# A change to a kernel

A Trainium2 kernel in raw Bass. Each change is traced through the code before it is run; then its result is given, and at the end why.

## The inputs

From the reference program:

~~~python
D_MODEL = 1024
BATCH = 1
SEQ = 128
DEPTH = 2
DEC_BATCH = 1
DEC_SEQ = 256
PAST_LEN = 128
GRID_W = 64
HEAD_DIM = 64
D_ATT = D_MODEL // 2
D_CMLP = D_MODEL // 4
D_CONV = D_MODEL - D_ATT - D_CMLP
D_MIX = D_ATT + D_CMLP + D_CONV
H_ATT = D_ATT // HEAD_DIM
H_CMLP = D_CMLP // HEAD_DIM
CHUNK = 128
CONV_W = 3
NA_KH = 8
NA_KW = 16
NA_QB = 16
NA_KB = 32
D_IN = 3 * D_ATT + 2 * D_CMLP + 3 * D_CONV
D_FF = 2816
N_EXPERTS = 8
TOP_K = 2
N_MOD = 6
EPS = 1e-6
NEG_INF = -1e30
N_DENSE = (DEPTH + 1) // 2
N_MOE = DEPTH // 2
kernel_name = "hybrid_natten_gmlp_shortconv_dit_step"
_drawn_inputs = setup_inputs
def setup_inputs(seed: int = 0) -> dict:
    key = jax.random.key(seed)
    ks = jax.random.split(key, 24)
    nrm = lambda k, shape, s: jax.random.normal(k, shape, jnp.float32) * s
    cache_shape = (DEC_BATCH, DEPTH, PAST_LEN, H_ATT, HEAD_DIM)
    return {
        'x_prompt': nrm(ks[0], (BATCH, SEQ, D_MODEL), 1.0),
        'x_sample': nrm(ks[1], (DEC_BATCH, DEC_SEQ, D_MODEL), 1.0),
        'cache_k': nrm(ks[2], cache_shape, 1.0),
        'cache_v': nrm(ks[3], cache_shape, 1.0),
        'c': nrm(ks[4], (DEC_BATCH, D_MODEL), 1.0),
        'c_ctx': nrm(ks[5], (D_MODEL,), 1.0),
        'w_ada': nrm(ks[6], (DEPTH, D_MODEL, N_MOD * D_MODEL), 0.5 * D_MODEL ** -0.5),
        'b_ada': nrm(ks[7], (DEPTH, N_MOD * D_MODEL), 0.01),
        'norm_g': 1.0 + nrm(ks[8], (DEPTH, 4, D_MODEL), 0.01),
        'w_in': nrm(ks[9], (DEPTH, D_MODEL, D_IN), D_MODEL ** -0.5),
        'w_out': nrm(ks[10], (DEPTH, D_MIX, D_MODEL), D_MIX ** -0.5),
        'rpb': nrm(ks[11], (DEPTH, H_ATT, 2 * NA_KH - 1, 2 * NA_KW - 1), 0.1),
        'g_v': 1.0 + nrm(ks[12], (DEPTH, D_CMLP), 0.01),
        'w_s': nrm(ks[13], (DEPTH, H_CMLP, CHUNK, CHUNK), CHUNK ** -0.5),
        'b_s': 1.0 + nrm(ks[14], (DEPTH, H_CMLP, CHUNK), 0.01),
        'w_conv': nrm(ks[15], (DEPTH, D_CONV, CONV_W), CONV_W ** -0.5),
        'w_ffn_gu': nrm(ks[16], (N_DENSE, D_MODEL, 2 * D_FF), D_MODEL ** -0.5),
        'w_ffn_d': nrm(ks[17], (N_DENSE, D_FF, D_MODEL), D_FF ** -0.5),
        'w_router': nrm(ks[18], (N_MOE, D_MODEL, N_EXPERTS), D_MODEL ** -0.5),
        'w_moe_gu': nrm(ks[19], (N_MOE, N_EXPERTS, D_MODEL, 2 * D_FF), D_MODEL ** -0.5),
        'w_moe_d': nrm(ks[20], (N_MOE, N_EXPERTS, D_FF, D_MODEL), D_FF ** -0.5),
    }
def setup_inputs(seed=0):
    import zlib
    import numpy as np
    out = dict(_drawn_inputs(seed))
    spreads = {}
    factors = {'rpb': 200.0,
     'g_v': 141.561,
     'b_s': 200.0,
     'cache_k': 8.0,
     'cache_v': 5.527,
     'norm_g': 2.875}
    for name, (base, spread) in spreads.items():
        noise = np.random.default_rng([zlib.crc32(name.encode()), seed]).standard_normal(out[name].shape)
        drawn = base * np.exp(spread * noise) if base else spread * noise
        out[name] = __import__('jax').numpy.asarray(drawn.astype(out[name].dtype))
    for name, factor in factors.items():
        out[name] = (out[name] * factor).astype(out[name].dtype)
    return out
~~~

## The kernel

This version passes the check below. Parts that the changes do not touch are left out, as marked.

~~~python
from contextlib import ExitStack
import concourse.bass as bass
from concourse import mybir
F32 = mybir.dt.float32
F32R = mybir.dt.float32r
I32 = mybir.dt.int32
U32 = mybir.dt.uint32
ALU = mybir.AluOpType
ACT = mybir.ActivationFunctionType
AX_X = mybir.AxisListType.X
P = 128
NT = 3
D = 1024
KT = D // P
DEPTH = 2
HD = 64
NH = 8
# ... lines 18 to 20 left out
OU = 3 * D_ATT
OVM = OU + D_CM
OB = OVM + D_CM
OC = OB + D_CV
OH = OC + D_CV
D_FF = 2816
FK = D_FF // P
NE = 8
N_MOD = 6
EPS = 1e-6
NEG = -1e30
GW = 64
KH, KW = 8, 16
NDR = 6
# ... lines 35 to 41 stand in the diff
SPL = 3
ADA_B = N_MOD * D // 512
WIN_B = 6
N_ADA, N_WIN, N_WOUT = 2 * ADA_B, 11, 4
GU_B = D_FF // 256
LAST_BLOCK = D_FF // 512
N_GU, N_WD = 2 * GU_B, FK // 2
N_FFN = N_GU + N_WD
HEAD = 4
MIXER = 10
WIN_SEQ = [6, 7, 0, 1, 2, 3, 4, 5, 10, 8, 9]
ADA_AFTER = [{p: [HEAD + p] for p in range(MIXER - HEAD)}, {1: [MIXER], 2: [MIXER + 1]}]
ADA_IN_FFN = [(0, i) for i in range(MIXER, ADA_B)] + [(1, i) for i in range(MIXER)]
ADA_IN_GU = {b + 1: pair for b, pair in enumerate(ADA_IN_FFN[:GU_B - 1])}
ADA_IN_WD = {2 * i + 1: pair for i, pair in enumerate(ADA_IN_FFN[GU_B - 1:])}
# ... lines 57 to 77 left out
STREAM = stream()
PLACE = {c: n for n, c in enumerate(STREAM)}
N_ROWS = 2 * NT * P
HALVED = [n for n, chunk in enumerate(STREAM) if chunk[0] != "ada"]
NTH = {n: m for m, n in enumerate(HALVED)}
# ... lines 83 to 88 left out
def build(nc, x_prompt, x_sample, cache_k, cache_v, c, c_ctx, w_ada, b_ada, norm_g, w_in, w_out, rpb,
          g_v, w_s, b_s, w_conv, w_ffn_gu, w_ffn_d, w_router, w_moe_gu, w_moe_d,
          y_prompt, y_sample, new_k, new_v, h_rows, y_rows, rpb_rows):
    with ExitStack() as ctx:
# ... lines 93 to 98 left out
        raw = [sb(f"raw{i}", [P, CHUNK]) for i in range(RING)]
# ... lines 100 to 103 left out
        rows = nc.sbuf_base + -nc.sbuf_base % 32
        xlo = sb("xlo", [P, KT, NT * P], F32R)
        assert nc.sbuf_base == rows + 4 * KT * NT * P
        xsum = nc.alloc_sbuf_tensor_at("xsum", [P, KT, NT * P], F32, offset=rows)
# ... lines 108 to 111 left out
        ident = sb("ident", [P, P])
# ... lines 113 to 149 left out
        ws = at("ws", 68608, [P, 4, P])
# ... lines 151 to 159 left out
        hsum = at("hsum", 33792, [P, FK, NT * P])
        pg = at("pg", 67584, [P, NT, 256])
        gated = pg[:, :, :].rearrange("p t n -> p (t n)")
# ... lines 163 to 175 left out
        cnt = at("cnt", 75616, [P, NE])
# ... lines 177 to 196 left out
        before = at("before", 76416, [P, P])
        pad = at("pad", 82240, [P, 2 * KW])
        ps = ctx.enter_context(nc.psum_tensor("ps", [P, 8, 512], F32))
# ... lines 200 to 203 left out
        s_raw = [sem(f"s_raw{i}") for i in range(RING)]
        s_hi = sem("s_hi")
        s_lo = sem("s_lo")
        s_pe = sem("s_pe")
# ... lines 208 to 260 left out
        s_sg = sem("s_sg")
        s_pm = sem("s_pm")
        s_ht = sem("s_ht")
        s_hhi = sem("s_hhi")
        s_hlo = sem("s_hlo")
# ... lines 266 to 275 left out
        s_more = sem("s_more")
        s_morea = sem("s_morea")
        s_mored = sem("s_mored")
# ... lines 279 to 282 left out
        s_glo = sem("s_glo")
# ... lines 284 to 286 left out
        s_scat = sem("s_scat")
        s_hxz = sem("s_hxz")
        s_hx = sem("s_hx")
        s_ye = sem("s_ye")
        s_yst = sem("s_yst")
# ... lines 292 to 298 left out
        s_rest = sem("s_rest")
# ... lines 300 to 319 left out
        def chunk_src(n):
            def rows(w, k):
# ... lines 322 to 333 left out
            if kind == "exp":
                if j < LAST_BLOCK * 4:
                    part = j % 4
# ... lines 337 to 367 left out
        N_REST = N_FFN - 2
# ... lines 369 to 371 left out
        GATHER_AT = {4: 0, 6: 1}
        TURN_AT = {4 * b + 5: b for b in range(LAST_BLOCK)}
        def units(b):
            return min(2 * b + 2, GU_B)
        def ktiles(b):
            return 4 if b < LAST_BLOCK else 2
        def block_width(b):
            return 512 if b < LAST_BLOCK else 256
        def gate_done(b):
            return 4 * b + 1
        def up_done(b):
            return 4 * b + 3 if b < LAST_BLOCK else 4 * b + 1
        def turn_steps(T, b):
            n = {1: 4, 2: 2, 3: 1}[T]
            out = []
            for i in range(0, ktiles(b), n):
                bank = 6 + b % 2 if T == 1 else 6 + i // n % 2
                out.append((bank, range(4 * b + i, 4 * b + min(i + n, ktiles(b)))))
            return out
        def up_bank(T, t, b):
# ... lines 392 to 397 stand in the diff
            return ps[:, 6 + i, :].rearrange("p (k n) -> p k n", k=4)
        class Chain:
            def __init__(self, eng, s):
                self.eng, self.s, self.n = eng, s, 0
            def __call__(self, ins):
                self.n += 1
                ins.then_inc(self.s, 1)
                self.eng.wait_ge(self.s, self.n)
        def tiles_of(eng, e):
            return eng.value_load(ntile[0:1, e:e + 1], min_val=1, max_val=len(SHAPES))
        def by_tiles(eng, name, part):
            entry = nc.cur_bb
            kinds = range(1, len(SHAPES) + 1)
            def label(kind, e):
                return f"{name}_{kind}_{e}" if e < NE else f"{name}_over"
# ... lines 413 to 432 left out
        def _(sp):
            def load(n):
                if n >= RING:
                    sp.wait_ge(s_pe, n - RING + 1)
                src, k = chunk_src(n)
                for to, of in zip(raw_parts(n % RING, k), src):
                    sp.dma_start(to, of).then_inc(s_raw[n % RING], 16)
# ... lines 440 to 452 left out
        def _(pool):
# ... lines 454 to 514 left out
            for l in range(DEPTH):
                if l:
# ... lines 517 to 526 left out
                    pool.wait_ge(s_pe, PLACE["ffn", 0, N_FFN - 1] + 1)
# ... lines 528 to 539 left out
                pool.dma_start(ws[:, :, :], w_s[l].rearrange("h p q -> p h q")).then_inc(s_ld[l][1], 16)
# ... lines 541 to 572 left out
            for t in range(NT):
                for k in range(2):
                    pool.indirect_dma_start(out=h_rows[:, :],
                                            out_offset=bass.IndirectOffsetOnAxis(ap=idx[:, k, t:t + 1], axis=0),
                                            in_=f[:, t, :], in_offset=None).then_inc(s_scat, 16)
# ... lines 578 to 580 left out
            pool.wait_ge(s_scat, 16 * 2 * NT)
# ... lines 582 to 586 left out
            def near_rows():
                pool.wait_ge(s_near_idx, 1)
                pool.wait_ge(s_yst, 16 * NT * (NE - 1))
                pool.wait_ge(s_ga, KT * NE)
                pool.wait_ge(s_more, KT * NE)
                for k in range(2):
                    if k:
                        pool.wait_ge(s_pe, PLACE["exp", NE - 1, N_GU - 1] + 1)
# ... lines 595 to 600 left out
            for e in range(NE):
                if e == NE - 1:
                    near_rows()
                pool.wait_ge(s_ye, NT * (e + 1))
                for i in range(NT):
                    pool.indirect_dma_start(out=y_rows[:, :],
                                            out_offset=bass.IndirectOffsetOnAxis(ap=lidx[:, e, i:i + 1], axis=0),
                                            in_=f[:, i, :], in_offset=None,
                                            bounds_check=N_ROWS - 1, oob_is_err=False).then_inc(s_yst, 16)
                if e + 2 < NE:
                    pool.wait_ge(s_ga, KT * (e + 2))
                    pool.wait_ge(s_more, KT * (e + 2))
                    rows_of(e + 2)
            pool.wait_ge(s_yst, 16 * NT * NE)
# ... lines 615 to 619 left out
        def _(act):
            chain = Chain(act, s_ac)
            state = {"n": 0}
            def split(n):
                m = NTH[n]
                act.wait_ge(s_raw[n % RING], 32 * (n // RING + 1))
                if m >= SPL:
                    act.wait_ge(s_pe, HALVED[m - SPL] + 1)
                act.activation(whi[m % SPL][:, :], raw[n % RING][:, :], ACT.Copy).then_inc(s_hi, 1)
            def upto(n):
                while state["n"] <= min(n, len(STREAM) - 1):
                    if state["n"] in NTH:
                        split(state["n"])
                    state["n"] += 1
# ... lines 634 to 659 left out
            def residual(s, l, half):
                r = 5 * l + 2 + 2 * half
                flat = hf[:, :, :].rearrange("p a n -> p (a n)")
                for t in range(NT):
# ... lines 664 to 666 left out
                    else:
                        if t < NT - 1:
                            act.wait_ge(s_y, 2 * s + t + 1)
                        else:
                            last = ("wout", l, N_WOUT - 1) if half == 0 else ("ffn", 0, N_FFN - 1)
                            act.wait_ge(s_pe, PLACE[last] + 1)
# ... lines 673 to 676 left out
            def near_sum(t):
                act.wait_ge(s_near[0][t], 16)
                act.wait_ge(s_near_idx, 1)
                act.activation(hx[:, t, :], hx[:, t, :], ACT.Copy, scale=near_gates[:, 0, t:t + 1]
                               ).then_inc(s_near_a, 1)
# ... lines 682 to 690 left out
            act.activation(sil[:, :, :], sil[:, :, :], ACT.Silu).then_inc(s_sil, 1)
            def gate_up(at, n1):
                def hi(b):
                    for i in range(2):
                        act.wait_ge(s_ht, 2 * b + i + 1)
                        act.activation(hhi[:, 2 * b + i, :], ps[:, 6 + i, 0:NT * P], ACT.Copy).then_inc(s_hhi, 1)
                for b in range(GU_B):
                    upto(at(2 * b + 3))
                    act.wait_ge(s_pe, at(2 * b + 1) + 1)
                    if b:
                        act.wait_ge(s_ht, 2 * b)
                    for t in range(NT):
                        ins = act.activation(pg[:, t, :], ps[:, 2 * t + b % 2, 0:256], ACT.Silu)
                    ins.then_inc(s_sg, 1)
                    if b:
                        hi(b - 1)
                upto(n1)
                hi(GU_B - 1)
            def picked(i):
                act.wait_ge(s_ga, 4 * i + 4)
                act.activation(xhi[:, 4 * i:4 * i + 4, 0:P], ps[:, 6 + i, :].rearrange("p (k n) -> p k n", k=4), ACT.Copy
                               ).then_inc(s_ghi, 4)
            def more(T, quarter, e):
                if T == 1:
                    return act.sem_inc(s_morea, KT)
                w = P * (T - 1)
                for kt in range(KT):
                    act.wait_ge(s_more, KT * e + kt + 1)
                    act.activation(xhi[:, kt, P:P + w], ps[:, 6 + kt % 2, 0:w], ACT.Copy).then_inc(s_morea, 1)
# ... lines 720 to 726 stand in the diff
                    if b:
                        act.wait_ge(s_ht, FK * k + 4 * b)
                    elif T > 1 and e:
                        act.wait_ge(s_yst, 16 * NT * e)
                    elif T > 1:
                        act.wait_ge(s_scat, 16 * 2 * NT)
                    for t in range(T):
                        ins = act.activation(gated_part(T, t, b), ps[:, t, 0:block_width(b)], ACT.Silu)
                    if quarter:
                        w = rest_width(b)
                        ins = act.activation(gated[:, REST_AT:REST_AT + w], ps[:, 2 + b % 2, 0:w], ACT.Silu)
                    ins.then_inc(s_sg, units(b) - units(b - 1) if b else 2)
                def hi(b):
                    for bank, kts in turn_steps(T, b):
                        act.wait_ge(s_ht, FK * k + kts.stop)
                        act.activation(hhi[:, kts.start:kts.stop, 0:P * T],
                                       ps[:, bank, 0:P * T * len(kts)].rearrange("p (k n) -> p k n", k=len(kts)),
                                       ACT.Copy).then_inc(s_hhi, len(kts))
                state["n"] = n0 + 2
# ... lines 746 to 759 left out
                if e == 0:
                    act.wait_ge(s_scat, 16 * 2 * NT)
                else:
                    act.wait_ge(s_yst, 16 * NT * e)
                if T + quarter < NT:
                    act.sem_inc(s_ye, NT - T - quarter)
                act.wait_ge(s_pe, n0 + N_FFN)
                for t in reversed(range(T)):
                    b = 2 * (NT - 1 - t)
                    act.activation(f[:, t, :], ps[:, b:b + 2, :].rearrange("p a n -> p (a n)"), ACT.Copy
                                   ).then_inc(s_ye, 1)
            def turned_qk(l, i):
# ... lines 772 to 779 left out
                act.activation(dst, src, ACT.Copy).then_inc(s_qka, 1)
            def exp(l, u):
# ... lines 782 to 790 left out
            def pt_copy(l, u):
# ... lines 792 to 798 left out
                act.activation(dst, src, ACT.Copy).then_inc(s_ptc, 1)
            def mixed(l, kt):
                act.wait_ge(s_mt, KT * l + kt + 1)
                act.activation(xhi[:, kt, :], ps[:, MIXED_BANK[kt], 0:384], ACT.Copy).then_inc(s_mhi, 1)
            def win(l):
                k = 0
                for p, w in enumerate(WIN_SEQ):
# ... lines 806 to 808 left out
                    for t in range(NT):
# ... lines 810 to 812 left out
                        if last:
                            if t < NT - 1:
                                act.wait_ge(s_win, 2 * WIN_B * l + 2 * k + t + 1)
                            else:
                                act.wait_ge(s_pe, n + 1)
# ... lines 818 to 868 left out
            for i in range(6):
                act.wait_ge(s_bt, i + 1)
                t, h = divmod(i, 2)
                act.activation(f[:, t, 512 * h:512 * h + 512], ps[:, 6 + i % 2, :], ACT.Copy).then_inc(s_btc, 1)
# ... lines 873 to 885 left out
        def _(dve):
            chain = Chain(dve, s_dv)
            state = {"n": 0}
            def split(n, rest=0):
                dve.wait_ge(s_hi, NTH[n] + 1)
                if rest:
                    dve.wait_ge(s_rest, rest)
                dve.tensor_tensor(wlo[n % RING][:, :], raw[n % RING][:, :], whi[NTH[n] % SPL][:, :].bitcast(F32),
                                  ALU.subtract).then_inc(s_lo, 1)
            def upto(n, e=None):
                while state["n"] <= min(n, len(STREAM) - 1):
                    if state["n"] in NTH:
                        c = None if e is None else state["n"] - PLACE["exp", e, 0]
                        split(state["n"], N_REST * e + c - 1 if c is not None and 2 <= c < N_FFN else 0)
                    state["n"] += 1
# ... lines 901 to 906 left out
            def ada(l, i):
                n = PLACE["ada", l, 2 * i + 1]
                dve.wait_ge(s_pe, n + 1)
# ... lines 910 to 914 left out
                if mod in (2, 5):
# ... lines 916 to 920 left out
                    dve.tensor_tensor(gate, gate, st[:, 1, 512 * h:512 * h + 512], ALU.mult).then_inc(s_modr, 1)
# ... lines 922 to 936 left out
            def scaled(s, l, half):
# ... lines 938 to 940 left out
                for t in range(NT):
                    inverse_rms(r, t)
                    dve.tensor_scalar(f[:, t, :], x[:, t, :], rs[:, r, t:t + 1], None, ALU.mult).then_inc(s_xn, 1)
# ... lines 944 to 962 left out
            def residual(s, l, half, tiles=range(NT)):
                r = 5 * l + 2 + 2 * half
                for t in tiles:
# ... lines 966 to 977 left out
                    dve.tensor_tensor(x[:, t, :], x[:, t, :], z1, ALU.add).then_inc(s_xr, 1)
            dve.memset(pad[:, :], 0.0).then_inc(s_padz, 1)
            dve.wait_ge(s_pad, 16 * DEPTH)
            rows = 7 * NH * DEPTH
# ... lines 982 to 985 left out
            def gate_up(at, n1, middle):
                def lo(b):
                    for i in range(2):
                        dve.wait_ge(s_hhi, 2 * b + i + 1)
                        dve.tensor_tensor(hlo[:, 2 * b + i, :], ps[:, 6 + i, 0:NT * P], hhi[:, 2 * b + i, :].bitcast(F32),
                                          ALU.subtract).then_inc(s_hlo, 1)
                for b in range(GU_B):
# ... lines 993 to 995 left out
                    dve.wait_ge(s_sg, b + 1)
                    for t in range(NT):
                        ins = dve.tensor_tensor(pg[:, t, :], pg[:, t, :], ps[:, 2 * t + b % 2, 256:512], ALU.mult)
                    ins.then_inc(s_pm, 1)
# ... lines 1000 to 1003 left out
            def picked(i):
                k = slice(4 * i, 4 * i + 4)
                dve.wait_ge(s_ghi, 4 * i + 4)
                dve.tensor_tensor(xlo[:, k, 0:P], ps[:, 6 + i, :].rearrange("p (k n) -> p k n", k=4),
                                  xhi[:, k, 0:P].bitcast(F32), ALU.subtract).then_inc(s_glo, 4)
            def more(T, quarter, e):
                if quarter:
                    dve.wait_ge(s_more, KT * (e + 1))
                    dve.tensor_copy(xsum[:, :, P:P + QUARTER],
                                    ps[:, 7, 0:KT * QUARTER].rearrange("p (k n) -> p k n", k=KT)).then_inc(s_mored, KT)
                    return
                if T == 1:
                    dve.sem_inc(s_mored, KT)
                    return
                w = P * (T - 1)
                for kt in range(KT):
                    dve.wait_ge(s_morea, KT * e + kt + 1)
                    dve.tensor_tensor(xlo[:, kt, P:P + w], ps[:, 6 + kt % 2, 0:w], xhi[:, kt, P:P + w].bitcast(F32),
                                      ALU.subtract).then_inc(s_mored, 1)
            def gathered(e, i):
                k = slice(4 * i, 4 * i + 4)
                dve.wait_ge(s_ghi, KT * e + 4 * i + 4)
                dve.tensor_tensor(xlo[:, k, 0:P], gathered_banks(i), xhi[:, k, 0:P].bitcast(F32), ALU.subtract
                                  ).then_inc(s_glo, 4)
            def near_choices():
                for k, h in enumerate((hot, hot1)):
                    dve.tensor_copy(is_last[:, k, :], h[:, :, NE - 1])
                    ins = dve.tensor_scalar(last_f[:, k, :], h[:, :, NE - 1], float(-(1 << 20)), float(1 << 20),
                                            ALU.mult, ALU.add)
                chain(ins)
                chain(dve.tensor_tensor(last_f[:, :, :], last_f[:, :, :], wsum[:, :, :], ALU.add))
                chain(dve.tensor_tensor(last_f[:, 0, :], last_f[:, 0, :], last_f[:, 1, :], ALU.min))
                dve.tensor_copy(last_idx[:, :], last_f[:, 0, :])
                dve.scalar_tensor_tensor(out=near[:, :, :], in0=is_last[:, :, :], scalar=float(1 << 20),
                                         in1=wsum[:, :, :], op0=ALU.mult, op1=ALU.add)
                chain(dve.tensor_tensor(is_last[:, :, :], is_last[:, :, :], gates[:, :, :], ALU.mult))
                dve.tensor_tensor(last_gate[:, :], is_last[:, 0, :], is_last[:, 1, :], ALU.add)
                dve.tensor_tensor(near_gates[:, :, :], gates[:, :, :], is_last[:, :, :], ALU.subtract
                                  ).then_inc(s_near_idx, 1)
            def near_sum(t):
                dve.wait_ge(s_near[1][t], 16)
                dve.wait_ge(s_near_a, t + 1)
# ... lines 1046 to 1052 stand in the diff
                    dve.wait_ge(s_sg, GU_B * k + units(b))
                    dve.wait_ge(s_pe, n0 + up_done(b) + 1)
                    for t in range(T):
                        bank, o = up_bank(T, t, b)
                        g = gated_part(T, t, b)
                        ins = dve.tensor_tensor(g, g, ps[:, bank, o:o + block_width(b)], ALU.mult)
                    if quarter:
                        w = rest_width(b)
                        g = gated[:, REST_AT:REST_AT + w]
                        ins = dve.tensor_tensor(g, g, ps[:, 2 + b % 2, w:2 * w], ALU.mult)
                    ins.then_inc(s_pm, units(b) - units(b - 1) if b else 2)
                def lo(b):
                    for bank, kts in turn_steps(T, b):
                        dve.wait_ge(s_hhi, FK * k + kts.stop)
                        ins = dve.tensor_tensor(hlo[:, kts.start:kts.stop, 0:P * T],
# ... lines 1068 to 1073 left out
                        ins.then_inc(s_hlo, len(kts))
# ... lines 1075 to 1095 left out
                if quarter:
                    if e == 0:
                        dve.wait_ge(s_scat, 16 * 2 * NT)
                    else:
                        dve.wait_ge(s_yst, 16 * NT * e)
                    dve.wait_ge(s_ye, NT * e + 1)
                    dve.wait_ge(s_pe, n0 + N_FFN)
# ... lines 1103 to 1105 left out
                    ins.then_inc(s_ye, 1)
# ... lines 1107 to 1118 left out
            def masked_bias(l):
                dve.wait_ge(s_ld[l][0], 16 * 2 * NH)
                dve.wait_ge(s_const, N_CONST)
                dve.tensor_tensor(bias[:, :, :].rearrange("p h (m k) -> p (h m) k", k=GW),
                                  bias[:, :, :].rearrange("p h (m k) -> p (h m) k", k=GW),
                                  win_mask[:, :].rearrange("p (a k) -> p a k", a=1).to_broadcast([P, NH * NDR, GW]),
                                  ALU.add).then_inc(s_bias, 1)
            def soft(l, u):
# ... lines 1127 to 1143 left out
                dve.tensor_scalar(nm[:, s, 1, :], nm[:, s, 0, :], -1.0, None, ALU.mult).then_inc(s_sm, 1)
            def out(l, u):
# ... lines 1146 to 1149 left out
                dve.tensor_tensor(pr[:, t, 64 * h:64 * h + 128].rearrange("p (a d) -> p a d", a=2),
                                  ps[:, 7, 0:128].rearrange("p (a d) -> p a d", a=2),
                                  rden[:, s, :].rearrange("p (a d) -> p a d", d=1).to_broadcast([P, 2, HD]),
                                  ALU.mult).then_inc(s_o, 1)
            def own_out(l):
                dve.wait_ge(s_pv, NU * l + N_OWN)
                chain(dve.reciprocal(rden[:, 0:N_OWN, :], den[:, 0:N_OWN, :]))
                dve.tensor_tensor(pr[:, 0, 0:D_ATT].rearrange("p (a d) -> p a d", d=HD),
# ... lines 1158 to 1160 left out
                                  ALU.mult).then_inc(s_o, N_OWN)
# ... lines 1162 to 1180 left out
            def convolve(l):
# ... lines 1182 to 1193 left out
                dve.tensor_tensor(yb, yb, yc, ALU.mult).then_inc(s_cvd, 1)
# ... lines 1195 to 1277 left out
            chain(dve.tensor_tensor(hot1[:, :, :], places, ixf[:, :, 1:2].to_broadcast([P, NT, NE]), ALU.is_equal))
            chain(dve.tensor_tensor(first[:, :, :], places, ixf[:, :, 0:1].to_broadcast([P, NT, NE]), ALU.is_gt))
            chain(dve.tensor_tensor(late[:, :, :].rearrange("p e t -> p (e t)").rearrange("p (t e) -> p t e", e=NE),
                                    places, ixf[:, :, 1:2].to_broadcast([P, NT, NE]), ALU.is_gt))
            dve.tensor_tensor(by_expert[:, 0], first[:, :, :],
                              late[:, :, :].rearrange("p e t -> p (e t)").rearrange("p (t e) -> p t e", e=NE), ALU.add)
            dve.tensor_tensor(by_expert[:, 2], hot[:, :, :], hot1[:, :, :], ALU.add).then_inc(s_hot, 1)
            dve.wait_ge(s_rte, 1)
            chain(dve.tensor_scalar(ge[:, :, 2], ge[:, :, 1], 1.0, None, ALU.add))
            chain(dve.reciprocal(gates[:, 0, :], ge[:, :, 2]))
            chain(dve.tensor_tensor(gates[:, 1, :], ge[:, :, 1], gates[:, 0, :], ALU.mult))
            upto(PLACE["exp", 0, 0] + 1)
            dve.wait_ge(s_pos, 1)
            off = ps[:, 3, NE:2 * NE]
            dve.tensor_copy(start[:, :], off)
# ... lines 1293 to 1299 stand in the diff
            dve.tensor_tensor(ntile[:, :], cnt[:, :], lg[:, 0, :], ALU.add).then_inc(s_nt, 1)
            dve.wait_ge(s_cols, 1)
            for t in range(NT):
                dve.tensor_scalar(pick[:, t, :], columns_of[:, :], rt[:, 0, 1, t:t + 1], rt[:, 0, 2, t:t + 1],
                                  ALU.is_equal, ALU.mult).then_inc(s_pick, 1)
            dve.tensor_tensor(where[:, 0, :, :], hot[:, :, :], by_expert[:, 1], ALU.mult)
            chain(dve.tensor_tensor(where[:, 1, :, :], hot1[:, :, :], by_expert[:, 1], ALU.mult))
            chain(dve.tensor_reduce(wsum[:, :, :], where[:, :, :, :], AX_X, ALU.add))
            dve.tensor_copy(idx[:, :, :], wsum[:, :, :]).then_inc(s_idx, 1)
            dve.wait_ge(s_slot, 1)
            chain(dve.tensor_tensor(late[:, :, :], slots[:, :, :],
                                    ps[:, 3, 0:NE].rearrange("p (e i) -> p e i", i=1).to_broadcast([P, NE, NT]),
                                    ALU.is_ge))
            chain(dve.scalar_tensor_tensor(out=late[:, :, :], in0=late[:, :, :], scalar=float(1 << 20),
                                           in1=slots[:, :, :], op0=ALU.mult, op1=ALU.add))
            dve.tensor_tensor(lidx[:, :, :], late[:, :, :],
                              start[:, :].rearrange("p (e i) -> p e i", i=1).to_broadcast([P, NE, NT]), ALU.add
# ... lines 1317 to 1322 left out
            for t in range(NT):
                dve.wait_ge(s_yl[t], 16)
                dve.wait_ge(s_near_d, t + 1)
                dve.scalar_tensor_tensor(out=y_last[:, t, :], in0=y_last[:, t, :], scalar=last_gate[:, t:t + 1],
                                         in1=hx[:, t, :], op0=ALU.mult, op1=ALU.add).then_inc(s_yc, 1)
# ... lines 1328 to 1331 left out
        def _(pe):
            def pe_done(ins):
                ins.then_inc(s_pe, 1)
# ... lines 1335 to 1338 left out
            def halves(n, k):
                return (whi[NTH[n] % SPL][:, :].rearrange("p (k n) -> p k n", k=k),
                        wlo[n % RING][:, :].rearrange("p (k n) -> p k n", k=k))
# ... lines 1342 to 1356 left out
            def ada(l, i):
# ... lines 1358 to 1366 left out
                for h in range(2):
                    n = PLACE["ada", l, 2 * i + h]
                    pe.wait_ge(s_raw[n % RING], 32 * (n // RING + 1))
# ... lines 1370 to 1528 left out
            def win(l):
                k = 0
                for p, w in enumerate(WIN_SEQ):
                    b, h = (w // 2, w % 2) if w < 10 else (5, 0)
                    width, kk = (512, 4) if b < 5 else (256, 8)
# ... lines 1534 to 1536 left out
                    pe.wait_ge(s_lo, NTH[n] + 1)
# ... lines 1538 to 1600 left out
            def wout(l):
                def wait(q):
                    pe.wait_ge(s_lo, NTH[PLACE["wout", l, q]] + 1)
# ... lines 1604 to 1622 left out
                down(NT, xhi, xlo, lambda q: PLACE["wout", l, q], KT, wait, s_y, between, first=steps, before=before)
# ... lines 1624 to 1630 left out
            def last_gates():
                pe.wait_ge(s_ye, NT * NE)
# ... lines 1633 to 1637 left out
            def turn(b):
                pe.wait_ge(s_pm, b + 1)
                for i in range(2):
                    if b:
                        pe.wait_ge(s_hlo, 2 * (b - 1) + i + 1)
                    for t in range(NT):
                        ins = pe.transpose(ps[:, 6 + i, P * t:P * t + P], pg[:, t, P * i:P * i + P], ident[:, :])
                    ins.then_inc(s_ht, 1)
            def gate_up(at, ready, middle, banks_free):
                for b in range(GU_B):
                    if b >= 2:
                        pe.wait_ge(s_pm, b - 1)
                    for h in range(2):
                        pe.wait_ge(s_lo, NTH[at(2 * b + h)] + 1)
# ... lines 1652 to 1666 left out
            def project(between):
                def place(q):
                    return PLACE["ffn", 0, N_GU + q]
                def wait(q):
                    pe.wait_ge(s_lo, NTH[place(q)] + 1)
                    pe.wait_ge(s_hlo, 2 * q + 2)
# ... lines 1673 to 1676 left out
                def even_banks():
                    pe.wait_ge(s_pm, GU_B)
                down(NT, hhi, hlo, place, FK, wait, s_y, then, even_banks)
            def dense():
                def middle(b):
                    if b in ADA_IN_GU:
                        if b >= 2:
                            pe.wait_ge(s_hlo, 2 * (b - 1))
# ... lines 1685 to 1690 left out
                def between(q):
                    if q in ADA_IN_WD:
                        if q == min(ADA_IN_WD):
                            pe.wait_ge(s_hlo, 2 * GU_B)
# ... lines 1695 to 1715 left out
            def more(T, quarter, e):
                if T + quarter == 1:
                    pe.sem_inc(s_more, KT)
                    return
                pe.wait_ge(s_glo, KT * (e + 1))
                for kt in range(KT):
                    rows = slice(P * kt, P * kt + P)
                    if quarter:
                        out = ps[:, 7, QUARTER * kt:QUARTER * kt + QUARTER]
                        if e:
                            ins = pe.transpose(out, hx[0:QUARTER, 1, rows], ident[0:QUARTER, 0:QUARTER])
                    else:
                        if kt >= 2:
                            pe.wait_ge(s_mored, KT * e + kt - 1)
                        out = ps[:, 6 + kt % 2, 0:P * (T - 1)]
                        for t in range(1, T) if e else ():
                            ins = pe.transpose(out[:, P * (t - 1):P * t], hx[:, t, rows], ident[:, :])
                    if e == 0:
                        w = QUARTER if quarter else P * (T - 1)
                        for t in range(NT):
                            ins = pe.matmul(out, f[:, t, rows], pick[:, t, P:P + w], start=(t == 0), stop=(t == NT - 1))
                    ins.then_inc(s_more, 1)
            def gathered(e, i):
                if i == 0:
                    pe.wait_ge(s_hx, 16 * NT * e)
                for k in range(4):
# ... lines 1742 to 1748 stand in the diff
                    steps = turn_steps(T, b)
                    for bank, kts in steps:
                        if T == 1 and b >= 2:
                            pe.wait_ge(s_hlo, FK * k + 4 * (b - 1))
                        elif T == 2 and b:
                            pe.wait_ge(s_hlo, FK * k + 4 * b)
                        elif T == 3 and kts.start >= 2:
                            pe.wait_ge(s_hlo, FK * k + kts.start - 1)
                        for i, kt in enumerate(kts):
                            o = P * (kt - 4 * b)
                            for t in range(T):
                                ins = pe.transpose(ps[:, bank, P * (T * i + t):P * (T * i + t) + P],
                                                   gated_part(T, t, b)[:, o:o + P], ident[:, :])
                        if not quarter:
                            ins.then_inc(s_ht, len(kts))
                    if not quarter:
                        return
                    if b:
                        pe.wait_ge(s_hlo, FK * k + 4 * b)
                    w = rest_width(b)
                    left = gated[:, REST_AT:REST_AT + w]
                    if w == P:
                        ins = pe.transpose(ps[:, REST_TURN[b], 0:P], left, ident[:, :])
                    else:
                        for r in range(2):
                            ins = pe.matmul(ps[64 * r:64 * r + 64, REST_TURN[b], 0:2 * QUARTER]
                                            .rearrange("p (i n) -> p i n", i=2), left,
                                            ident[:, :].rearrange("p (i r n) -> p i r n", i=2, r=2)[:, :, r, :],
                                            start=True, stop=True)
                    ins.then_inc(s_ht, ktiles(b))
                def rest_gate_up(c, weights):
                    b, part = divmod(c, 4)
# ... lines 1781 to 1793 left out
                def rest_split(c):
                    if c == 0:
                        pe.wait_ge(s_mored, KT * (e + 1))
                        if e:
                            pe.wait_ge(s_ye, NT * e)
                    pe.wait_ge(s_lo, NTH[n0 + c] + 1)
                    return rest_gate_up(c, [v.bitcast(F32) for v in halves(n0 + c, 4)])
                def rest(c):
# ... lines 1802 to 1804 left out
                    pe.wait_ge(s_raw[n % RING], 32 * (n // RING + 1))
                    if c < N_GU:
                        b = c // 4
                        if c % 4 == 0 and b >= 2:
                            pe.wait_ge(s_pm, GU_B * k + units(b - 2))
                        ins = rest_gate_up(c, [raw[n % RING][:, :].rearrange("p (k n) -> p k n", k=4)])
                    else:
                        q = c - N_GU
                        if q == 0:
                            pe.wait_ge(s_pm, GU_B * k + units(LAST_BLOCK - 1))
                        pe.wait_ge(s_hlo, FK * k + 2 * q + 2)
# ... lines 1816 to 1822 left out
                    ins.then_inc(s_rest, 1)
                def gate_up_chunk(c):
                    b, part = divmod(c, 4)
                    if c == 0:
                        pe.wait_ge(s_glo, KT * (e + 1))
                        if T > 1:
                            pe.wait_ge(s_mored, KT * (e + 1))
                        if e:
                            pe.wait_ge(s_ye, NT * e if T > 1 else NT * (e - 1) + 1)
                    elif c == 2 and e:
                        pe.wait_ge(s_ye, NT * e)
                    elif part == 0:
                        pe.wait_ge(s_sg, GU_B * k + units(b - 1))
                    elif part == 2:
                        pe.wait_ge(s_pm, GU_B * k + units(b - 1))
                    pe.wait_ge(s_lo, NTH[n0 + c] + 1)
                    hi, lo = halves(n0 + c, 4)
                    for t in range(T):
                        for kk in range(4):
                            kt = 4 * (part % 2) + kk
                            ins = three(ps[:, t if part < 2 else T + t, :], xhi[:, kt, P * t:P * t + P],
                                        xlo[:, kt, P * t:P * t + P], hi[:, kk, :], lo[:, kk, :], kt == 0, kt == KT - 1)
                    return ins
                def wait(q):
                    n = n0 + N_GU + q
                    if q == 0 and e:
                        pe.wait_ge(s_ye, NT * e)
                    if q == 0 and T > 1:
                        pe.wait_ge(s_pm, GU_B * (k + 1))
                    if q == 0 and quarter:
                        pe.wait_ge(s_hlo, FK * k + 16)
                    pe.wait_ge(s_lo, NTH[n] + 1)
                    pe.wait_ge(s_hlo, FK * k + 2 * q + 2)
                def between(q):
# ... lines 1857 to 1861 left out
                    if e < NE - 1 and q in GATHER_AT:
                        if q == min(GATHER_AT):
                            pe.wait_ge(s_hlo, FK * (k + 1))
# ... lines 1865 to 1877 left out
                down(T, hhi, hlo, lambda q: PLACE["exp", e, N_GU + q], FK, wait, None, between,
                     bank=lambda t: 2 * (NT - 1 - t))
                if not quarter:
                    pe.sem_inc(s_rest, N_REST)
# ... lines 1882 to 1941 left out
~~~

## The check

Each version is built for the chip and then run in the instruction-level simulator with its race detector on. The run must end, and the outputs must be finite and agree with the reference within bounds. A version can fail by a data race, a semaphore race, a deadlock, NaN or inf, wrong values, a read of memory that it has not written, or a refusal by the build. The simulator fills memory that was never written with NaN and refuses most reads of bytes that still belong to an earlier tile.

## Change 1, to the kernel above

~~~diff
--- before.py
+++ after.py
@@ -35,7 +35,8 @@
 ROWS = 4
 SCALE = HD ** -0.5
 QUARTER = P // 4
-SHAPES = [(1, 0), (1, 1), (2, 0), (3, 0)]
+HALF = P // 2
+SHAPES = [(0, 0), (1, 0), (1, 1), (2, 0), (3, 0)]
 CHUNK = 2048
 RING = 6
 X_AFTER = 5
@@ -392,6 +393,14 @@
             return (T + t, 0) if b < LAST_BLOCK else (t, 256)
         def gated_part(T, t, b):
             return gated[:, 0:block_width(b)] if T == 1 else f[:, t, 0:block_width(b)]
+        DOWN_BANK = 4
+        def half_gated(b):
+            return gated[:, 256 * (b % 2):256 * (b % 2) + block_width(b) // 2]
+        def half_gate(b):
+            return ps[:, 2 * (b % 2), 0:block_width(b) // 2]
+        def half_up(b):
+            w = block_width(b) // 2
+            return ps[:, 2 * (b % 2) + 1, 0:w] if b < LAST_BLOCK else ps[:, 2 * (b % 2), w:2 * w]
         def rest_width(b):
             return block_width(b) // 4
         def gathered_banks(i):
@@ -720,7 +729,36 @@
             def gathered(e, i):
                 act.wait_ge(s_ga, KT * e + 4 * i + 4)
                 act.activation(xhi[:, 4 * i:4 * i + 4, 0:P], gathered_banks(i), ACT.Copy).then_inc(s_ghi, 4)
+            def half_expert(e):
+                n0, k = PLACE["exp", e, 0], e + 1
+                act.sem_inc(s_hi, N_FFN - 2)
+                act.sem_inc(s_morea, KT)
+                act.sem_inc(s_hhi, FK)
+                for b in range(LAST_BLOCK + 1):
+                    act.wait_ge(s_pe, n0 + gate_done(b) + 1)
+                    act.wait_ge(s_ht, FK * k + 4 * (b - 1) if b > 1 else FK * k)
+                    act.activation(half_gated(b), half_gate(b), ACT.Silu
+                                   ).then_inc(s_sg, units(b) - units(b - 1) if b else 2)
+                state["n"] = n0 + N_FFN
+                for q in range(FK // 2):
+                    if e < NE - 1 and q in GATHER_AT:
+                        gathered(e + 1, GATHER_AT[q])
+                    if e == NE - 1 and 7 <= q < 7 + NT:
+                        near_sum(q - 7)
+                upto(n0 + N_FFN + 1)
+                if e == 0:
+                    act.wait_ge(s_scat, 16 * 2 * NT)
+                else:
+                    act.wait_ge(s_yst, 16 * NT * e)
+                act.sem_inc(s_ye, NT - 1)
+                act.wait_ge(s_pe, n0 + N_FFN)
+                for j in range(2):
+                    ins = act.activation(f[0:HALF, 0, 512 * j:512 * j + 512],
+                                         ps[HALF * j:HALF * j + HALF, DOWN_BANK, :], ACT.Copy)
+                ins.then_inc(s_ye, 1)
             def expert(T, quarter, e):
+                if T == 0:
+                    return half_expert(e)
                 n0, k = PLACE["exp", e, 0], e + 1
                 def silu(b):
                     act.wait_ge(s_pe, n0 + gate_done(b) + 1)
@@ -1046,7 +1084,38 @@
                 dve.wait_ge(s_near_idx, 1)
                 dve.scalar_tensor_tensor(out=hx[:, t, :], in0=y_near[1][:, t, :], scalar=near_gates[:, 1, t:t + 1],
                                          in1=hx[:, t, :], op0=ALU.mult, op1=ALU.add).then_inc(s_near_d, 1)
+            def half_expert(e):
+                n0, k = PLACE["exp", e, 0], e + 1
+                for i in range(2):
+                    ins = dve.tensor_copy(xsum[:, 4 * i:4 * i + 4, 0:HALF], gathered_banks(i)[:, :, 0:HALF])
+                ins.then_inc(s_mored, KT)
+                dve.sem_inc(s_lo, N_FFN - 2)
+                def mult(b):
+                    dve.wait_ge(s_sg, GU_B * k + units(b))
+                    dve.wait_ge(s_pe, n0 + up_done(b) + 1)
+                    dve.tensor_tensor(half_gated(b), half_gated(b), half_up(b), ALU.mult
+                                      ).then_inc(s_pm, units(b) - units(b - 1) if b else 2)
+                def copy(b):
+                    n = ktiles(b) // 2
+                    dve.wait_ge(s_hhi, FK * (k + 1))
+                    dve.wait_ge(s_ht, FK * k + 4 * b + ktiles(b))
+                    for i in range(n):
+                        ins = dve.tensor_copy(hsum[:, 4 * b:4 * b + 2 * n, 0:HALF].rearrange("p (j i) n -> p i j n", i=n)[:, i],
+                                              ps[:, 6 + b % 2, P * i:P * i + P].rearrange("p (j n) -> p j n", j=2))
+                    ins.then_inc(s_hlo, ktiles(b))
+                for b in range(LAST_BLOCK + 1):
+                    mult(b)
+                    copy(b)
+                state["n"] = n0 + N_FFN
+                for q in range(FK // 2):
+                    if e < NE - 1 and q in GATHER_AT:
+                        gathered(e + 1, GATHER_AT[q])
+                    if e == NE - 1 and 7 <= q < 7 + NT:
+                        near_sum(q - 7)
+                upto(n0 + N_FFN + 1)
             def expert(T, quarter, e):
+                if T == 0:
+                    return half_expert(e)
                 n0, k = PLACE["exp", e, 0], e + 1
                 over = e if quarter else None
                 def mult(b):
@@ -1293,7 +1362,9 @@
             chain(dve.tensor_copy(by_expert[:, 1], ps[:, 0:NT, 64:64 + NE]))
             chain(dve.tensor_tensor(by_expert[:, 1], by_expert[:, 1],
                                     start[:, :].rearrange("p (t e) -> p t e", t=1).to_broadcast([P, NT, NE]), ALU.add))
-            chain(dve.tensor_scalar(cnt[:, :], ps[:, 3, 0:NE], float(P), None, ALU.is_gt))
+            chain(dve.tensor_scalar(cnt[:, :], ps[:, 3, 0:NE], float(HALF), None, ALU.is_gt))
+            chain(dve.scalar_tensor_tensor(out=cnt[:, :], in0=ps[:, 3, 0:NE], scalar=float(P), in1=cnt[:, :],
+                                           op0=ALU.is_gt, op1=ALU.add))
             chain(dve.scalar_tensor_tensor(out=cnt[:, :], in0=ps[:, 3, 0:NE], scalar=float(P + QUARTER), in1=cnt[:, :],
                                            op0=ALU.is_gt, op1=ALU.add))
             chain(dve.tensor_scalar(lg[:, 0, :], ps[:, 3, 0:NE], float(2 * P), 1.0, ALU.is_gt, ALU.add))
@@ -1742,7 +1813,74 @@
                     kt = 4 * i + k
                     ins = pe.transpose(ps[:, 6 + i, P * k:P * k + P], hx[:, 0, P * kt:P * kt + P], ident[:, :])
                 ins.then_inc(s_ga, 4)
+            def half_expert(e):
+                n0, k = PLACE["exp", e, 0], e + 1
+                def turn(b):
+                    pe.wait_ge(s_pm, GU_B * k + units(b))
+                    if b >= 2:
+                        pe.wait_ge(s_hlo, FK * k + 4 * (b - 1))
+                    for i in range(ktiles(b) // 2):
+                        ins = pe.transpose(ps[:, 6 + b % 2, P * i:P * i + P], half_gated(b)[:, P * i:P * i + P],
+                                           ident[:, :])
+                    ins.then_inc(s_ht, ktiles(b))
+                def weights(c, k):
+                    n = n0 + c
+                    if c < 2:
+                        pe.wait_ge(s_lo, NTH[n] + 1)
+                        return [v.bitcast(F32) for v in halves(n, k)]
+                    pe.wait_ge(s_raw[n % RING], 32 * (n // RING + 1))
+                    return [raw[n % RING][:, :].rearrange("p (k n) -> p k n", k=k)]
+                def gate_up_chunk(c):
+                    b, part = divmod(c, 4)
+                    if c == 0:
+                        pe.wait_ge(s_mored, KT * (e + 1))
+                        if e:
+                            pe.wait_ge(s_ye, NT * (e - 1) + 1)
+                    elif c == 2 and e:
+                        pe.wait_ge(s_ye, NT * e)
+                    elif part == 0 and b >= 2:
+                        pe.wait_ge(s_pm, GU_B * k + units(b - 2))
+                    ws = weights(c, 4)
+                    w = block_width(b) // 2
+                    for kk in range(4):
+                        kt = 4 * (part % 2) + kk
+                        for i, v in enumerate(ws):
+                            for j in range(2):
+                                rows = slice(HALF * j, HALF * j + HALF)
+                                if b < LAST_BLOCK:
+                                    o, m = (half_gate(b) if part < 2 else half_up(b))[rows, :], v[:, kk, w * j:w * j + w]
+                                else:
+                                    o = ps[rows, 2 * (b % 2), 0:2 * w].rearrange("p (a n) -> p a n", a=2)
+                                    m = v[:, kk, :].rearrange("p (a n) -> p a n", a=2)[:, :, w * j:w * j + w]
+                                ins = pe.matmul(o, xsum[:, kt, 0:HALF], m, start=(kt == 0 and i == 0),
+                                                stop=(kt == KT - 1 and i == len(ws) - 1))
+                    pe_done(ins)
+                pe.sem_inc(s_more, KT)
+                for c in range(N_GU):
+                    gate_up_chunk(c)
+                    if c in TURN_AT:
+                        turn(TURN_AT[c])
+                for q in range(FK // 2):
+                    if q == 0 and e:
+                        pe.wait_ge(s_ye, NT * e)
+                    pe.wait_ge(s_hlo, FK * k + 2 * q + 2)
+                    w = weights(N_GU + q, 2)[0]
+                    for i in range(2):
+                        kt = 2 * q + i
+                        for j in range(2):
+                            ins = pe.matmul(ps[HALF * j:HALF * j + HALF, DOWN_BANK, :], hsum[:, kt, 0:HALF],
+                                            w[:, i, 512 * j:512 * j + 512], start=(kt == 0), stop=(kt == FK - 1))
+                    pe_done(ins)
+                    if q == 1:
+                        turn(LAST_BLOCK)
+                    if e < NE - 1 and q in GATHER_AT:
+                        if q == min(GATHER_AT):
+                            pe.wait_ge(s_hlo, FK * (k + 1))
+                        gathered(e + 1, GATHER_AT[q])
+                pe.sem_inc(s_rest, N_REST)
             def expert(T, quarter, e):
+                if T == 0:
+                    return half_expert(e)
                 n0, k = PLACE["exp", e, 0], e + 1
                 def turn(b):
                     pe.wait_ge(s_pm, GU_B * k + units(b))
~~~

### Trace

1. The hunks, in order.
 - `SHAPES` gains `(0, 0)` in front; `HALF` = 64.
 - Helpers: `DOWN_BANK` 4; `half_gated` (`gated` columns 0:256 or 256:512); `half_gate` and `half_up` (banks 0/1 and 2/3).
 - ACT `half_expert`: `s_hi`, `s_morea`, `s_hhi`, `s_sg`, `s_ye`; writes `gated`, `f`.
 - DVE `half_expert`: `xsum`, `hsum`, `s_mored`, `s_lo`, `s_pm`, `s_hlo`.
 - `cnt`: one more threshold.
 - PE `half_expert`: banks 0-3, 4, 6, 7; `s_ht`, `s_more`, `s_pe`, `s_rest`.

2. Kind selection. `cnt` = (n>64)+(n>128)+(n>160), and `ntile` adds (n>256)+1. For n = 64, 65, 129, 161, 257 it is 1, 2, 3, 4, 5, which matches the five `SHAPES`. `max_val=len(SHAPES)` follows. Each `cnt` step is chained, with one PSUM input. The branch body of `by_tiles` is left out.

3. Semaphore totals of one half expert. N_FFN = 33, N_GU = 22, FK = 22, GU_B = 11.
 - `s_hi` and `s_lo`: 31 each, the first two chunks having been split already.
 - `s_sg` and `s_pm`: 2,2,2,2,2,1 = 11.
 - `s_ht` and `s_hlo`: 4·5+2 = 22. `s_hhi`: 22.
 - `s_more`, `s_morea`, `s_mored`: 8 each.
 - `s_ye`: 2+1 = 3. `s_pe`: 22+11 = 33. `s_rest`: 31.
 
 All equal what the next expert's bases (`FK * k`, `GU_B * k`, `NT * e`) expect. `upto(n0 + N_FFN + 1)` splits two chunks of the next expert, leaving `state["n"]` at its n0 + 2.

4. Can the early `sem_inc(s_hi, 31)` release a split too soon? ACT's last split precedes the `f` copies of the previous expert, and all `s_hi` increments come from ACT in program order. The Trainium skill warns that a sequencer-only increment may pass an engine instruction still in flight. Here a wait `act.wait_ge(s_pe, n0 + N_FFN)` and copies lie between. How `sem_inc` is emitted is not printed. A small doubt remains. For `s_lo`, DVE's two `xsum` copies lie between.

5. Input. DVE copies `gathered_banks(i)[:, :, 0:HALF]`, banks 6 and 7. Are they filled? The previous `gathered(e, 1)` on DVE waited on `s_ghi`, which follows `s_ga`, so PE's transposes and ACT's reads are done; `picked` does this for e = 0. PE overwrites bank 6 in `turn(0)` only after `s_mored` and `s_pm`, both behind the copies. Closed.

6. `xsum` shares bytes with `xlo`, and the same DVE wrote `xlo` in `gathered`. This is write after write on one strict FIFO engine, with no wait on itself. Neither is a read after write, which is the stale case that the skill measures. The later write is a separate instruction after splits and a branch. PE, the only reader, waits `s_mored` and never reads `xlo` here. Whether the detector wants a wait for this pair is not shown; some risk stays. The next expert's `gathered` writes `xlo` and `xhi` at q = 4 and 6, after `s_ga`, so after all gate/up reads.

7. Weights. c < 2: PE waits `s_lo` and uses `whi` and `wlo` as F32, two matmuls. c ≥ 2: it waits `s_raw[n % RING]` at 32·(n//6+1) and reads `raw`. SP reloads that slot only at `s_pe` ≥ n+1, after the read. For the next expert's chunk n0+33, ACT waits `s_pe` ≥ n0+31 before rewriting its `whi` slot; chunks 0 and 1 are long done.

8. Gate and up matmuls. Stationary `xsum[:, kt, 0:64]`, output partitions 64j to 64j+63. b = 0: c = 0,1 write bank 0, c = 2,3 write bank 1; j = 0 takes weight columns 0:256, j = 1 takes 256:512. `start` for j = 0 clears quadrants 0 and 1, for j = 1 quadrants 2 and 3, so neither clears the other. b = 5: width 256, w = 128; output `ps[rows, 2, 0:256]` as 2×128, moving `[:, :, 128j:128j+128]` of 2×256: gate at 0:128, up at 128:256, as `half_up` reads. F32 by F32 is legal.

9. Bank reuse. c = 8 (b = 2, bank 0) waits `s_pm` ≥ 11k+2, so ACT's and DVE's reads of block 0 are done. c = 20 (bank 2) waits `units(3)` = 8. For e > 0, c = 0 waits NT(e-1)+1: after a three-tile expert, ACT's first copy frees banks 0 and 1. c = 2 waits NT·e before bank 1, and bank 2 follows. After a half expert, the early 2 on `s_ye` lets c = 0 in, but bank 0's last reads (block 4) were waited for by PE in `turn(4)`. Bank 4 is behind NT·e. For e = 0, `s_mored` comes after DVE's reads of banks 0-3.

10. `gated` reuse. ACT block 2 writes columns 0:256 after `s_ht` ≥ 22k+4, which is turn 0. Blocks 0 and 1 wait 22k, all earlier turns. DVE multiplies after `s_sg` and `s_pe`; PE turns after `s_pm`.

11. Layout of the turn. `gated` row 64j+n, column 128i+r holds feature w·j+128i+r. Transposed at `ps[:, 6 + b % 2, 128i + 64j + n]`. `copy` sends it to k-tile 4b + (w/128)·j + i: for b = 1, i = 1, j = 1 k-tile 7, correct; for b = 5, n = 1, k-tiles 20 and 21. The shapes are [128, 2, 64] on both sides.

12. Turn banks and deadlock. `turn(2)` into bank 6 waits `s_hlo` ≥ 22k+4, copy(0). Turns run at c = 5, 9, 13, 17, 21; DVE runs mult(b), copy(b). copy(4) needs turn(4) after c = 21, then mult(5), then `turn(5)` at q = 1; PE at q = 0, 1 needs only `s_hlo` 22k+2 and +4. copy(5) then meets 22k+22, needed at q = 4 before `gathered` takes banks 6 and 7. No cycle.

13. `hsum` aliasing. It spans 33792 to 67584, up to `pg`; only `hsum` columns 0:64 are written and read. Earlier readers of the region are behind the turn. The aliases of `y_near` are left out, but its second load waits for the last gate/up chunk, when `xsum` is dead.

14. Down. Bank 4, rows 64j, weight columns 512j:512j+512, 22 k-tiles, one start per half. ACT copies rows 64:128 to `f[0:HALF, 0, 512:1024]`, start partitions 64 to 0 with 64 rows; it waits `s_yst` or `s_scat` and `s_pe` n0+33 first. Does Pool scatter stale rows 64:127? `late` adds 1<<20 where the slot is at or above the count, so `bounds_check` drops them. Pool waits all three of `s_ye`, and the last comes with the second copy.

15. Weighing. No certain fault was met: counts, bank order, layout and the PE/DVE interleave close. The riskiest new access is DVE's write of `xsum` over `xlo`, closed for its reader by `pe.wait_ge(s_mored, KT * (e + 1))` and left with some risk for the writer (step 6); next come the early `sem_inc`s and the unseen branch code. The forecast is a pass, with a race report as the main alternative.

Verdict before the run: it passes the check (chance of passing: 77 in 100).

### Result

The version failed with a semaphore race.

~~~text
SemaphoreRace: Activation (I-2537) increments semaphore 110:s_hi from 98 to 129 and is not ordered after DVE (I-10097)'s wait for it >= 97, which can be met by Activation (I-2996) (incremented it to 97) and also by this update: on hardware the wait may pass after either.
~~~

## Trying a fix

ACT's 98-to-129 update is `act.sem_inc(s_hi, N_FFN - 2)`, 31 at once, added by the change. The counts fit expert 1: 2·(11+4) + 33 + 33 = 96 earlier splits, so its first two give 97 and 98. DVE's wait for 97 belongs to the first. Step 4 leans on a wait for `s_pe` and copies in between, but that wait covers the previous expert's chunks, and nothing shows those two splits complete or DVE past its wait. The bulk increment must follow the counted increments: an ACT wait on `s_hi` for `NTH[n0 + 1] + 1` supplies that without involving DVE. DVE's `sem_inc(s_lo, N_FFN - 2)` has the same slip: it is not ordered after the splits before it; the `xsum` copies are no completion wait. It needs the matching `s_lo` wait.

~~~diff
--- before.py
+++ after.py
@@ -732,4 +732,5 @@
             def half_expert(e):
                 n0, k = PLACE["exp", e, 0], e + 1
+                act.wait_ge(s_hi, NTH[n0 + 1] + 1)
                 act.sem_inc(s_hi, N_FFN - 2)
                 act.sem_inc(s_morea, KT)
@@ -1087,4 +1088,5 @@
             def half_expert(e):
                 n0, k = PLACE["exp", e, 0], e + 1
+                dve.wait_ge(s_lo, NTH[n0 + 1] + 1)
                 for i in range(2):
                     ins = dve.tensor_copy(xsum[:, 4 * i:4 * i + 4, 0:HALF], gathered_banks(i)[:, :, 0:HALF])
~~~

Both bulk increments now follow completion of the two splits, so a wait for 97 or 98 has its counted increments first. Both splits are issued before the branch, so neither wait can deadlock, and no total changes. For experts after the first, the DVE wait also places the `xsum` writes after the `xlo` writes under them. The other bulk increments appear ordered through `s_pe`, `s_hlo` or `s_yst`. A second fault in the half path, hidden until now, is the main risk. Chance of passing: 75 in 100.

The patched version passed the check.

The pass bears out the ordering for `s_hi`; it was not run on a chip. The patch cures the fault and keeps the half path. The `s_lo` wait was not tested alone, so its need is unproven. That both splits precede the branch, and the `xlo` order claimed for later experts, rest partly on left-out lines.

## Why change 1 failed

For a wait for at least a count, an increment that the wait did not count is safe when it is ordered after the wait, or after the increments that the wait counted. Here the bulk step was ordered after neither. The first clause is the message's wording; the second is borne out by the passing run, whose new wait on ACT does not involve DVE.

In the printed path without the change, each `s_hi` step is attached to the split that it announces, and ACT's instructions complete in order, so a later step cannot overtake an earlier one.

Harm on a chip is possible but not shown: the Trainium skill's page on PSUM puts semaphore operations among the sequencer-only instructions and says that an increment on a trailing nop is no completion signal, but how `sem_inc` is emitted is not printed.

The trace in hindsight. Step 4 went wrong. It asked the right question, whether the bulk increment could overtake ACT's own splits, but leaned on "all `s_hi` increments come from ACT in program order" and left "a small doubt". Program order is not enough for a `sem_inc` behind engine instructions. The wait that the step named ends the old expert and says nothing of the new splits. Nor did it ask whether DVE's `split` had passed its waits, the other way to be safe: the first ACT wait in `half_expert` that implies this is the one for `gate_done(0)`, after the `sem_inc`.

Step 4 also dismissed `s_lo` because two `xsum` copies lie between, though copies without a wait do not show that the earlier splits are complete. Step 3's totals are right but say nothing about order.

Step 6 left the `xlo`/`xsum` pair to DVE's FIFO order. No printed run tests that pair without the patch's wait in front of it. Step 15 carried the slip of step 4 into the forecast of a pass and ranked the early `sem_inc`s behind the `xsum` write.

To carry over. When a path adds an increment that some wait on the semaphore does not count, such as one bulk `sem_inc` in place of per-chunk increments, check for each such wait that the increment is ordered after that wait, or after the increments that the wait counts. Matching totals and a single incrementing engine do not by themselves show it.
